# A change to a kernel

A Trainium2 kernel in raw Bass. Each change is traced through the code before it is run; then its result is given, and at the end why.

## The inputs

From the reference program:

~~~python
D_MODEL = 2048
BATCH = 1
SEQ = 256
DEPTH = 2
N_EVEN = (DEPTH + 1) // 2
N_ODD = DEPTH // 2
A_HEAD_DIM = 64
A_HEADS = D_MODEL // 128
A_KV_HEADS = A_HEADS // 8
A_WIDTH = A_HEADS * A_HEAD_DIM
A_KV_WIDTH = A_KV_HEADS * A_HEAD_DIM
WINDOW = 128
A_BLOCK = 128
ROPE_THETA = 10000.0
B_HEAD_DIM = 128
B_HEADS = (D_MODEL // 2) // B_HEAD_DIM
B_WIDTH = B_HEADS * B_HEAD_DIM
B_CHUNK = 16
LB_FLOOR = 1e-30
C_HEAD_DIM = 128
C_HEADS = D_MODEL // C_HEAD_DIM
C_WIDTH = C_HEADS * C_HEAD_DIM
C_BLOCK = 128
EVEN_SPLITS = [A_WIDTH, A_KV_WIDTH, A_KV_WIDTH, A_WIDTH, B_WIDTH, B_WIDTH, B_WIDTH, B_WIDTH]
EVEN_IN = sum(EVEN_SPLITS)
EVEN_MIX = A_WIDTH + B_WIDTH
ODD_IN = 4 * C_WIDTH
EPS = 1e-6
HEAD_DIM = 128
N_HEADS = D_MODEL // HEAD_DIM
BRANCH_WIDTH = N_HEADS * HEAD_DIM
DSWA_PATTERNS = ((128, 1), (512, 4), (2048, 16))
N_GROUPS = 3
DSWA_QBLOCK = 128
MOBA_BLOCK = 256
MOBA_TOPK = 3
MOBA_QCHUNK = 16
N_MIXERS = 2
N_A = (DEPTH + 1) // 2
N_B = DEPTH // 2
NEG = -1e30
def setup_inputs(seed=0):
    out = dict(first_inputs(seed))
    for name, value in second_inputs(seed + 1).items():
        if name != "x":
            out[name + "_2"] = value
    return out
def setup_inputs(seed=0):
    import zlib
    import numpy as np
    out = dict(_drawn_inputs(seed))
    spreads = {}
    factors = {'ln_even': 4.323,
     'q_norm_a': 8.0,
     'k_norm_a': 8.0,
     'sinks_a': 8.0,
     'g_norm_b': 6.285,
     'ln_odd': 5.235,
     'norm_w_2': 8.0,
     'mod_b_2': 5.685,
     'final_norm_w_2': 2.843}
    for name, (base, spread) in spreads.items():
        noise = np.random.default_rng([zlib.crc32(name.encode()), seed]).standard_normal(out[name].shape)
        drawn = base * np.exp(spread * noise) if base else spread * noise
        out[name] = __import__('jax').numpy.asarray(drawn.astype(out[name].dtype))
    for name, factor in factors.items():
        out[name] = (out[name] * factor).astype(out[name].dtype)
    return out
~~~

## The kernel

This version passes the check below. Parts that the changes do not touch are left out, as marked.

~~~python
from contextlib import ExitStack
from dataclasses import dataclass, field
import numpy as np
import concourse.bass as bass
from concourse import mybir
F32 = mybir.dt.float32
F32R = mybir.dt.float32r
U32 = mybir.dt.uint32
ALU = mybir.AluOpType
ACT = mybir.ActivationFunctionType
AXIS_X = mybir.AxisListType.X
P = 128
SEQ = 256
TILES = SEQ // P
D = 2048
KT = D // P
CHUNK = 512
UNIT_K = 2
UNIT = UNIT_K * CHUNK
PAIRS = KT // UNIT_K
H_RING = PAIRS + 1
HPC = CHUNK // P
EPS = 1e-6
LAYERS = 4
A_DIM, A_HEADS, A_KV = 64, 16, 2
B_HEADS = 8
HEADS = 16
LB_FLOOR = 1e-30
LN_SHIFT = 50
NEG = -1e30
RAW_N, SPLIT_N, SLOT_N = 5, 4, 12
AHEAD = 3
HEAD_PAIRS = 2
FIRST = 1024
FOLD = 32
WIDE_K, WIDE = 2 * UNIT_K, CHUNK // 2
QUAD = 4
TURN = UNIT // QUAD
AQ, AK, AV, AG = 0, 1024, 1152, 1280
BQ, BF, BI, BG = 2304, 3328, 4352, 5376
C_IDENT, C_ONES, C_EPS, C_FIXED = 0, P, 2 * P, 2 * P + 1
E_LEVEL, E_WINDOW, E_COS, E_SIN, E_TABLES = 0, 7 * P, 9 * P, 9 * P + 64, 10 * P
E_QK_NORM, E_G_NORM, E_ALL = 10 * P, 11 * P, 12 * P
M_STICK, M_TRI, M_ODD = 0, 3 * P, 4 * P
M_DIL, M_MOBA, M_SECOND = 0, 8 * P, 10 * P
MASK_W = max(M_ODD, M_SECOND)
LEVELS = [1, 2, 4, 8, 16, 32, 64]
FAR = 1e30
SLOPES = [float(np.exp2(np.float32(-8.0) * np.float32(i) / np.float32(HEADS))) for i in range(1, HEADS + 1)]
V_LN_EVEN, V_NORM, V_C, V_LB, V_LN_ODD = 0, KT, 3 * KT, 4 * KT, 4 * KT + B_HEADS
V_ROWS = 5 * KT + B_HEADS
EXP_LN = "natural_log_exp_and_others"
# ... lines 53 to 89 left out
    def __init__(self, engine):
        self.engine, self.seen = engine, {}
    def wait_ge(self, sem, n):
        if n > self.seen.get(sem.name, 0):
            self.seen[sem.name] = n
            self.engine.wait_ge(sem, n)
class Steps:
    def __init__(self, sem):
        self.sem, self.n = sem, 0
    def one(self):
        self.n += 1
        return 1
class Tables:
    def __init__(self, act):
        self.act, self.held = act, None
    def exp_ln(self):
        if self.held != EXP_LN:
            self.act.preload_act_table_set(EXP_LN)
            self.held = EXP_LN
    def other(self):
        self.held = None
def up(a, s):
    return a.rearrange("p (b two s) -> p b two s", two=2, s=s)[:, :, 1, :]
def down(a, s):
    return a.rearrange("p (b two s) -> p b two s", two=2, s=s)[:, :, 0, :]
def columns(c):
    return slice(c * CHUNK, (c + 1) * CHUNK)
# ... lines 117 to 164 left out
    stage: int = 0
    part: int = 0
    third: int = 0
    k: int = 0
    half: int = 0
    n: int = 0
    banks: tuple = ()
    t_banks: tuple = ()
    o_bank: int = 0
    chunk: object = None
    unit: object = None
    before: dict = field(default_factory=dict)
    h_free: int = 0
    ready: int = 0
    fine: int = 0
    dve_n: int = 0
    act_n: int = 0
@dataclass
class Use:
    sem: object
    count: int
ORDER = ["rows", "squares", "split", "mod_start", "mod", "unit", "evac", "turn", "resid", "sum", "row", "gate", "mod_fold", "mod_cols",
         "xn", "hin", "pv", "av", "ho", "ho_copy", "ho_sum", "ho_norm", "ho_scale", "ex", "zp", "wm", "tr", "rc", "hout", "mod_gate", "hg_mm", "hg_cross", "keysT", "queryT", "kT_copy", "qT_copy",
         "qk", "z", "rot", "rot_norm", "dup", "hg_soft", "hg_decay", "hg_exp", "small", "rows2", "masks", "final_row", "weigh", "final"]
class Plan:
    def __init__(self):
        self.units = []
        self.chunks = []
        self.slots = {}
        self.slot_of = {}
        self.ready = {}
        self.fetches = []
    def at(self, slot, kind, **fields):
        item = fields.pop("item", None) or Item(**fields)
        self.slots.setdefault(slot, []).append((kind, item))
        return item
    def chunk(self, layer, phase, w, col0, form, to, **fields):
        c = Chunk(len(self.chunks), layer, phase, w, col0, form, to, **fields)
        self.chunks.append(c)
        return c
    def run(self, chunk, pairs=range(PAIRS)):
        for i, pair in enumerate(pairs):
            self.units.append(Unit(len(self.units), chunk, pair, pair * UNIT_K, i == 0, i == PAIRS - 1))
        chunk.last = len(self.units) - 1
    def wide(self, layer, phase, w, col0, **fields):
        return [self.chunk(layer, phase, w, col0 + part * WIDE, "wide", "slot", width=WIDE, unit_k=WIDE_K, part=part, **fields)
                for part in range(2)]
    def run_wide(self, chunks):
        for c in chunks:
            for i in range(KT // WIDE_K):
                self.units.append(Unit(len(self.units), c, 2 * i + 1, i * WIDE_K, i == 0, i == KT // WIDE_K - 1))
            c.last = len(self.units) - 1
# ... lines 217 to 234 left out
def out_projection(plan, layer, w, order):
    cs = []
    for c in range(D // CHUNK):
        ch = plan.chunk(layer, 2 * layer + 1, w, c * CHUNK, "token", "resid", col=c * CHUNK)
        plan.run(ch, order)
        cs.append(ch)
    return cs
def window_items(plan, group, start, step):
    for n in range(16):
        s = int(start + n * step)
        it = plan.at(s, "qk", layer=0, group=group, head=group * 8 + n // 2, tile=n % 2, banks=(0,), t_banks=(1,), o_bank=2)
        plan.at(s + 1, "ex", item=it)
        plan.at(s + 2, "tr", item=it)
        plan.at(s + 3, "pv", item=it)
    return s + 3
def hgrn_items(plan, group, start, step):
    for stage, after in enumerate((0, 1, 3, 4, 6)):
        plan.at(start + after, "hg_soft", group=group, stage=stage)
    for stage, after in ((0, 2), (2, 4), (3, 7)):
# ... lines 254 to 256 left out
        at = int(s + 1 + n * step)
# ... lines 258 to 266 left out
        it = plan.at(h, "ho", group=group, tile=tile, banks=(3,))
        for j, kind in enumerate(("ho_copy", "ho_sum", "ho_norm", "ho_scale")):
            plan.at(h + (1, 2, 2, 3)[j], kind, item=it)
    return h + 3
def soft_items(plan, layer, group, start, step):
    for n in range(HPC * TILES):
        s = int(start + n * step)
        split = layer == 2
        it = plan.at(s, "qk", layer=layer, group=group, head=group * HPC + n // 2, tile=n % 2,
                     banks=(n % 2,), t_banks=(2,) if split else (2 + n % 2,), o_bank=3 if split else 2 + n % 2)
        plan.at(s + 1, "ex", item=it)
        plan.at(s + 2, "tr", item=it)
        plan.at(s + (4 if split else 3), "pv", item=it)
    return s + (4 if split else 3)
def stick_items(plan, group, start, step):
    for n in range(HPC):
        s = int(start + n * step)
        it = plan.at(s, "z", layer=1, group=group, head=group * HPC + n, banks=(n % 2,), t_banks=(2,), o_bank=3)
        plan.at(s + 1, "zp", item=it)
        plan.at(s + 3, "rc", item=it)
        plan.at(s + 4, "wm", item=it)
        plan.at(s + 6, "av", item=it)
    return s + 6
def gates(plan, chunks, done):
    slots = [max(ch.last, after) + 1 for ch, after in zip(chunks, done)]
    order = sorted(range(len(chunks)), key=lambda i: slots[i])
    for n, i in enumerate(order):
        chunks[i].gate_n = 4 * chunks[i].layer + n + 1
        plan.at(slots[i], "gate", layer=chunks[i].layer, chunk=chunks[i])
    return slots
def halves(plan, layer, outs, gated, out_order, boundary, h):
    first = min(u.n for u in plan.units if u.chunk.phase == 2 * layer)
    last_in = {u.pair: u.n for u in plan.units if u.chunk.phase == 2 * layer}
    last_out = {u.pair: u.n for u in plan.units if u.chunk.phase == 2 * layer + 1}
    for p in range(PAIRS):
        m = len(h["last"])
        free = h["last"][m - H_RING] + 1 if m >= H_RING else 0
        slot = boundary + 0.1 + 0.2 * p if p < HEAD_PAIRS else first + p - HEAD_PAIRS
        if layer == 1:
            slot = max(free, first - PAIRS + 2) if p < PAIRS - 2 else first + p - PAIRS + 3
        it = plan.at(slot, "hin", layer=layer, pair=p, n=m, banks=(m % 4,), h_free=free)
        if p == 0 and layer != 1:
            it.fine = max(layer, 1)
            it.banks = (m % 4, (m + 2) % 4)
            plan.units[first].fine = it.fine
        if layer >= 2:
            plan.at(boundary if p < HEAD_PAIRS else boundary + 0.2 if p == HEAD_PAIRS else slot - 1, "xn", item=it)
        h["index"][2 * layer, p] = m
        h["last"].append(last_in[p])
    ready = {}
    for i, ch in enumerate(outs):
        for j in range(2):
            ready[ch.col // 256 + j] = (gated[i], ch.gate_n)
    before = 0
    for p in out_order:
        m = len(h["last"])
        free = h["last"][m - H_RING] + 1 if m >= H_RING else 0
        slot = max(ready[p][0] + 2, free, before + 1)
        before = slot
        assert slot < min(u.n for u in plan.units if u.chunk.phase == 2 * layer + 1 and u.pair == p), (layer, p, slot)
        plan.at(slot, "hout", layer=layer, pair=p, n=m, banks=(2 + m % 2,), h_free=free,
                ready=ready[p][1])
        h["index"][2 * layer + 1, p] = m
        h["last"].append(last_out[p])
def modulation(plan, j, lo, hi):
    layer, third = divmod(j, 3)
    plan.at(lo - 3, "mod_start", third=j, ready=lo - 3)
    for i in range(2 * KT):
        slot = lo + (hi - lo) * i // (2 * KT)
# ... lines 336 to 341 left out
        for part in range(4):
            plan.at(slot + 1 + part, "mod_gate", third=j, layer=layer, part=part, banks=(3,))
def make_plan(t, s):
    plan = Plan()
# ... lines 346 to 351 left out
    it = plan.at(kv.last + 1, "rot", group=2, stage=0)
# ... lines 353 to 356 left out
    it = plan.at(kv.last + 7, "keysT", banks=(0,))
# ... lines 358 to 365 left out
        it = plan.at(r, "rot", group=g, stage=0)
# ... lines 367 to 369 left out
        for part in range(2):
# ... lines 371 to 479 left out
        slot = u.n - AHEAD
        if slot < 0:
            slot = -1 + 0.2 * u.n
        elif slot in ends[1:]:
# ... lines 484 to 487 left out
def number(plan, s, h):
    out_n = {"slot": 0, "resid": 0, "feature": 0}
    plan.chunks.sort(key=lambda c: c.last)
# ... lines 491 to 511 left out
                c.psum_sem, c.psum_n = (s.evac_done if b.to == "slot" else s.x_done), b.out_n
    held = {}
    count = {}
    def use(it, kind, banks, sem, n):
        it.before[kind] = [held[b] for b in banks if b in held]
        for b in banks:
            held[b] = Use(sem, n)
    order = sorted(plan.slots)
    walk = []
    for slot in order:
        walk += sorted(plan.slots[slot], key=lambda w: ORDER.index(w[0]))
    plan.walk = walk
    for kind, it in walk:
        n = count[kind] = count.get(kind, 0) + 1
        if kind in ("hin", "hout"):
            assert it.n == count.get("half", 0), (kind, it.layer, it.pair, it.n, count)
            count["half"] = it.n + 1
        if kind == "rows":
            use(it, kind, (3,), s.vec_ready, 1)
        elif kind == "rows2":
            use(it, kind, it.banks, s.vec_ready, 2)
        elif kind == "row":
            use(it, kind, it.banks, s.row_ready, n)
        elif kind == "xn":
            it.dve_n = count["xn_dve"] = count.get("xn_dve", 0) + (it.pair < HEAD_PAIRS)
            it.act_n = count["xn_act"] = count.get("xn_act", 0) + (it.pair != 1)
        elif kind == "hin":
            if it.layer >= 2:
                it.ready = count["val"] = count.get("val", 0) + 1
            use(it, kind, it.banks, s.h_done, it.n + 1)
        elif kind == "hout":
            use(it, kind, it.banks, s.h_done, it.n + 1)
        elif kind == "qk":
            it.n = n - 1
            use(it, kind, it.banks, s.masked, n)
        elif kind == "tr":
            assert it.n == n - 1
            use(it, kind, it.t_banks, s.prob_t, n)
        elif kind == "pv":
            assert it.n == n - 1
            use(it, kind, (it.o_bank,), s.pv_out, n)
        elif kind == "z":
            it.n = n - 1
            use(it, kind, it.banks, s.logsig, n)
        elif kind == "rc":
            use(it, kind, it.t_banks, s.rc_read, n)
        elif kind == "av":
            use(it, kind, (it.o_bank,), s.av_out, n)
        elif kind == "keysT":
            use(it, kind, it.banks, s.keys_t, 1)
        elif kind == "queryT":
# ... lines 563 to 584 left out
    plan.h_index = h["index"]
    ring = [None] * RAW_N
    for kind, it in walk:
# ... lines 588 to 594 left out
    plan.raw = {}
    for j, (u, it, _) in enumerate(plan.fetches):
        key = ("unit", u.n) if u else ("mod", it.n)
        plan.raw[key] = (j % RAW_N, j // RAW_N + 1)
class Memory:
    def __init__(self, nc, ctx):
        def sb(name, shape, dt=F32):
            return ctx.enter_context(nc.sbuf_tensor(name, shape, dt))
# ... lines 603 to 617 left out
        self.mod_vec = sb("mod_vec", [P, 2 * KT])
        sums = sb("sums", [P, D // FOLD])
        self.mod_fold = sums[:, :]
# ... lines 621 to 629 left out
        self.proj = [ctx.enter_context(nc.psum_tensor(f"proj{i}", [P, 2 * CHUNK], F32)) for i in range(2)]
        self.att = ctx.enter_context(nc.psum_tensor("att", [P, 4 * CHUNK], F32))
        self.rstd_diag = self.work_a[:, 0:TILES * P].rearrange("p (a n) -> p a n", a=TILES)
        self.ln_rows = self.work_b[:, 0:P]
        self.vec_rows = self.work_b[:, P:2 * P]
        self.rstd_row = self.gate_row[:, 3 * CHUNK:3 * CHUNK + SEQ]
        self.even_tables = self.gate_row
        self.qk_norm = self.gate_row[:, E_QK_NORM:E_QK_NORM + 2 * A_DIM]
        self.g_norm = self.gate_row[:, E_G_NORM:E_G_NORM + P]
        self.ident = self.fixed[:, C_IDENT:C_IDENT + P]
        self.ones = self.fixed[:, C_ONES:C_ONES + P]
        self.eps = self.fixed[:, C_EPS:C_EPS + 1]
        self.tri = self.masks[:, M_TRI:M_TRI + P]
        self.stick_mask = self.masks[:, M_STICK:M_STICK + 3 * P]
    def bank(self, b, lo=0, hi=CHUNK):
        return self.att[:, b * CHUNK + lo:b * CHUNK + hi]
    def halves(self, place):
        return self.h[:, place, :, 0, :], self.h[:, place, :, 1, :]
    def in_tiles(self, a):
        return a.rearrange("p (k a n) -> p k a n", k=UNIT_K, a=TILES)
    def in_order(self, h, layer):
        if layer == 2:
            return h.rearrange("p k (n a) -> p k a n", a=TILES)
        return h.rearrange("p k (a n) -> p k a n", a=TILES)
    def col(self, row):
        return self.vec[:, row:row + 1]
    def rstd(self, tile):
        return self.row_rstd[:, 1, tile:tile + 1]
    def query_rstd(self, tile):
        return self.row_rstd[:, 2, tile:tile + 1]
    def lb(self, i):
        return self.lb_vec[:, i * B_HEADS:(i + 1) * B_HEADS]
    def half(self, c):
        return self.feature(c.slot)[:, 2 * c.part:2 * c.part + 2, :]
    def val(self, it):
        return self.slots[4][:, it.n % 2 * CHUNK:(it.n % 2 + 1) * CHUNK].rearrange("p (k n) -> p k n", k=UNIT_K)
    def token(self, i):
        return self.slots[i][:, :].rearrange("p (a n) -> p a n", a=TILES)
    def feature(self, i):
        return self.slots[i][:, :].rearrange("p (h n) -> p h n", h=HPC)
    def stationary(self, i, h, tile):
        return self.slots[i][:, :].rearrange("p (t h n) -> p t h n", t=TILES, h=HPC)[:, tile, h, :]
    def moving(self, i, h):
        return self.slots[i][:, :].rearrange("p (t h n) -> p t h n", t=TILES, h=HPC)[:, :, h, :]
    def turn_into(self, c, a):
        return self.slots[c.slot][:, :].rearrange("p (b a j) -> p b a j", a=QUAD, j=FOLD)[:, :, a, :]
    def keys(self):
        return self.slots[2][:, :].rearrange("p (g v n) -> p g v n", g=A_KV, v=2)
    def head_rstd(self, group):
        lo, n = ((0, 16), (16, 16), (0, 4))[group]
        return self.head_sums[:, :, lo:lo + n]
    def prob(self, it):
        if it.layer == 0:
            r = (it.n % 4) * 256
            total = (it.tile + 1) * P
            return self.mod_acc[:, r:r + total], self.mod_acc[:, 1024 + r:1024 + r + total]
        depth, total = (3, 4 * P) if it.layer == 2 else (4, (it.tile + 1) * P)
        r = (it.n % depth) * (1536 // depth)
        return self.work_a[:, r:r + total], self.work_b[:, r:r + total]
    def stick(self, it):
        r = (it.n % 2) * 768
        return (self.work_a[:, r:r + 384], self.work_a[:, r + 384:r + 768],
                self.work_b[:, r:r + 384], self.work_b[:, r + 384:r + 768])
    def stat(self, it):
        return [self.stats[:, it.n % 4, j:j + 1] for j in range(5)]
    def hgrn(self):
        return [self.slots[6 + j] for j in range(6)]
class Signals:
    def __init__(self, nc, ctx):
        def sem(name):
            return ctx.enter_context(nc.semaphore(name))
# ... lines 701 to 721 left out
        self.h_mm_first = sem("h_mm_first")
        self.h_hi_first = sem("h_hi_first")
        self.h_first = sem("h_first")
        self.val_first = sem("val_first")
        self.val_ready = sem("val_ready")
# ... lines 727 to 736 left out
        self.h_mm = sem("h_mm")
        self.h_hi = sem("h_hi")
        self.h_done = sem("h_done")
# ... lines 740 to 745 left out
        self.mod_vec_ready = sem("mod_vec_ready")
# ... lines 747 to 809 left out
def tensor_tail(pe, w, m, s, plan, c):
    for tile in range(TILES):
        o = m.proj[c.n % 2][:, tile * CHUNK:(tile + 1) * CHUNK]
        for u in plan.units[c.last - 1:c.last + 1]:
            w.wait_ge(s.lo_dve, u.n + 1)
            w.wait_ge(s.h_done, plan.h_index[c.phase, u.pair] + 1)
            place = plan.h_index[c.phase, u.pair] % H_RING
            h_hi, h_lo = m.halves(place)
# ... lines 818 to 827 left out
def tensor_unit(pe, w, m, s, plan, u):
# ... lines 829 to 837 left out
    if u.fine:
        w.wait_ge(s.h_first, u.fine)
    else:
        w.wait_ge(s.h_done, plan.h_index[c.phase, u.pair] + 1)
    if u.first and c.psum_sem is not None:
        w.wait_ge(c.psum_sem, c.psum_n)
    x_hi, x_lo = m.halves(plan.h_index[c.phase, u.pair] % H_RING)
    ring = u.n % SPLIT_N
    hi = m.w_hi[ring][:, 0:c.unit_k * c.width].rearrange("p (k n) -> p k n", k=c.unit_k)
    lo = m.w_lo[ring][:, 0:c.unit_k * c.width].rearrange("p (k n) -> p k n", k=c.unit_k)
# ... lines 848 to 862 left out
    for kk in range(c.unit_k):
        if u.fine and kk == 1:
            w.wait_ge(s.h_done, plan.h_index[c.phase, u.pair] + 1)
        start, stop = u.first and kk == 0, u.last and kk == c.unit_k - 1
        if c.form in ("token", "turn"):
# ... lines 868 to 891 left out
        pe.matmul(m.bank(it.banks[0], 0, keys), q, k, start=True, stop=True).then_inc(s.qk_done, 1)
# ... lines 893 to 899 left out
    for g, tiles, at in blocks:
# ... lines 901 to 946 left out
def tensor_hgrn(pe, w, m, s, plan, kind, it):
    F, Q, I, T, K, S = m.hgrn()
# ... lines 949 to 972 left out
    else:
        w.wait_ge(s.selected, 16 * (it.group + 1))
        w.wait_ge(s.cross_ready, it.group + 1)
        w.wait_ge(s.evac_done, plan.ready["i"][it.group].out_n)
        cross = m.work_b[:, 1024:1536]
        v = m.token(8)
# ... lines 979 to 985 left out
MOD_MM = (1, 2, 6, 7, 8, 12)
def tensor_program(pe, m, s, plan):
    w = Once(pe)
    for kind, it in plan.walk:
# ... lines 990 to 993 left out
        elif kind == "rows":
            w.wait_ge(s.const_landed, 16)
            w.wait_ge(s.ln_landed, 16)
            pe.transpose(m.bank(3, 0, KT), m.ln_rows[0:KT, :], m.ident[0:KT, 0:KT]).then_inc(s.rows_mm, 1)
        elif kind == "rows2":
            w.wait_ge(s.rows_landed, 64)
# ... lines 1000 to 1007 left out
        elif kind == "hin":
# ... lines 1009 to 1018 left out
            for j in range(UNIT_K):
# ... lines 1020 to 1023 left out
                if it.fine and j == 0:
                    done.then_inc(s.h_mm_first, 1)
            done.then_inc(s.h_mm, 1)
        elif kind == "hout":
            w.wait_ge(s.gated, it.ready)
            for j in range(UNIT_K):
                k = it.pair * UNIT_K + j
                for tile in range(TILES):
                    at = j * SEQ + tile * P
                    done = pe.transpose(m.bank(it.banks[0], at, at + P), m.mixed[:, tile, k * P:(k + 1) * P], m.ident)
            done.then_inc(s.h_mm, 1)
        elif kind == "qk":
            tensor_qk(pe, w, m, s, plan, it)
# ... lines 1037 to 1045 left out
        elif kind in ("z", "rc", "av"):
            tensor_stick(pe, w, m, s, plan, kind, it)
        elif kind in ("hg_mm", "hg_cross", "ho"):
# ... lines 1049 to 1066 left out
        elif kind == "mod_cols":
            w.wait_ge(s.mod_folded, 2 * it.n)
            pe.matmul(m.bank(3, 0, D // FOLD), m.fold_ones, m.mod_fold, start=True, stop=True).then_inc(s.mod_mm, 1)
        elif kind == "mod_gate":
            w.wait_ge(s.mod_done, 2 * KT * (it.third + 1))
            pe.matmul(m.bank(it.banks[0]), m.ones, m.mod_acc[:, columns(it.part)], start=True, stop=True).then_inc(s.mod_mm, 1)
def scalar_hgrn(act, w, m, s, plan, kind, it, own, tables):
    if kind in ("hg_soft", "hg_exp"):
        tables.exp_ln()
    F, Q, I, T, K, S = m.hgrn()
    g = it.group
    if kind == "hg_soft" and it.stage == 0:
        w.wait_ge(s.hg_abs, 2 * g + 1)
        act.activation(T[:, :], T[:, :], ACT.Exp, scale=-1.0).then_inc(s.hg_texp, 1)
    elif kind == "hg_soft" and it.stage in (1, 4):
        n = 2 * g + (1 if it.stage == 1 else 2)
        w.wait_ge(s.hg_texp, n)
        act.activation(T[:, :], T[:, :], ACT.Ln, bias=1.0).then_inc(s.hg_log, 1)
    elif kind == "hg_soft" and it.stage == 2:
        w.wait_ge(s.hg_soft, 2 * g + 1)
        act.activation(K[:, :], K[:, :], ACT.Exp, scale=-1.0).then_inc(s.hg_kexp, 1)
        w.wait_ge(s.hg_soft, 2 * g + 2)
        w.wait_ge(s.lb_ready, 1)
# ... lines 1090 to 1093 left out
    elif kind == "hg_soft" and it.stage == 3:
        w.wait_ge(s.hg_abs, 2 * g + 2)
        act.activation(T[:, :], T[:, :], ACT.Exp, scale=-1.0).then_inc(s.hg_texp, 1)
    elif kind == "hg_exp":
        size = (LEVELS + [P])[it.stage]
# ... lines 1099 to 1108 left out
    elif kind == "hg_cross":
        w.wait_ge(s.cross_mm, g + 1)
        act.activation(m.work_b[:, 1024:1536], m.bank(3), ACT.Copy).then_inc(s.cross_ready, 1)
    elif kind == "ho_copy":
        n = 2 * g + it.tile + 1
        half = slice(it.tile * CHUNK, (it.tile + 1) * CHUNK)
        w.wait_ge(s.ho_mm, n)
        act.activation(Q[:, half], m.bank(3), ACT.Copy)
        act.activation(S[:, half], m.bank(3), ACT.Square, scale=float(P) ** -0.5).then_inc(s.ho_sq, 1)
def scalar_program(act, m, s, plan, t, out):
    w = Once(act)
    tables = Tables(act)
    own = Steps(s.act_step)
    act.dma_start(m.ln_rows[0:KT, :], t["ln_even"].rearrange("l (k p) -> (l k) p", p=P)).then_inc(s.ln_landed, 16)
    at = 0
    for name, n in (("norm_w_2", 2 * KT), ("c_2", KT), ("lower_bounds", B_HEADS), ("ln_odd", KT)):
        rows = t[name].rearrange("l (k p) -> (l k) p", p=P)
        act.dma_start(m.vec_rows[at:at + n, :], rows).then_inc(s.rows_landed, 16)
        at += n
    for kind, it in plan.walk:
        if kind == "split":
            u = it.unit
            i, use = plan.raw["unit", u.n]
            size = u.chunk.unit_k * u.chunk.width
            w.wait_ge(s.raw_landed[i], 16 * use)
            w.wait_ge(s.unit_done, u.n - SPLIT_N + 1)
            act.activation(m.w_hi[u.n % SPLIT_N][:, 0:size], m.raw[i][:, 0:size], ACT.Copy).then_inc(s.hi_ready, 1)
        elif kind == "evac" and (it.chunk.out_n or it.chunk.wide_n):
            c = it.chunk
# ... lines 1138 to 1147 left out
            if c.wide_n:
                sums = ps[:, :].rearrange("p (b two n) -> p b two n", two=2, n=SEQ)
                act.activation(m.half(c), sums[:, :, 1, :], ACT.Copy).then_inc(s.wide_half, 1)
            if c.feature_n and c.out_n:
                w.wait_ge(s.evac_feature, c.feature_n)
# ... lines 1153 to 1183 left out
        elif kind == "row":
            w.wait_ge(s.row_mm, it.layer + 1)
            act.activation(m.rstd_row, m.bank(it.banks[0], 0, SEQ), ACT.Copy).then_inc(s.row_ready, 1)
        elif kind == "hin" and it.layer < 2:
            hi = m.halves(it.n % H_RING)[0]
            w.wait_ge(s.vec_ready, it.layer + 1)
            if it.fine:
                w.wait_ge(s.h_mm_first, it.fine)
            w.wait_ge(s.unit_done, it.h_free)
            for j in range(UNIT_K):
                part = slice(j * SEQ, (j + 1) * SEQ)
                k = (V_LN_EVEN, V_LN_ODD)[it.layer] + it.pair * UNIT_K + j
                if j == 1 or not it.fine:
                    w.wait_ge(s.h_mm, it.n + 1)
                ps = m.bank(it.banks[j if it.fine else 0])
                done = act.activation(hi[:, j, :], ps[:, part], ACT.Copy, scale=m.col(k))
                if it.fine and j == 0:
                    done.then_inc(s.h_hi_first, 1)
            done.then_inc(s.h_hi, 1)
        elif kind == "xn" and it.pair != 1:
            w.wait_ge(s.rstd_ready, it.layer + 1)
            cols = slice(it.pair * UNIT_K * P, (it.pair + 1) * UNIT_K * P)
            for tile in range(TILES):
                if it.pair >= HEAD_PAIRS or tile == 1:
                    done = act.activation(m.mixed[:, tile, cols], m.x_res[:, tile, cols], ACT.Copy, scale=m.rstd(tile))
            done.then_inc(s.xn_act, 1)
        elif kind == "hin":
            hi, val = m.halves(it.n % H_RING)[0], m.val(it)
            w.wait_ge(s.unit_done, it.h_free)
            rest = 0
            if it.fine:
                rest = 1
                w.wait_ge(s.val_first, it.layer - 1)
                act.activation(hi[:, 0, :], val[:, 0, :], ACT.Copy).then_inc(s.h_hi_first, 1)
            w.wait_ge(s.val_ready, it.ready)
            act.activation(hi[:, rest:, :], val[:, rest:, :], ACT.Copy).then_inc(s.h_hi, 1)
        elif kind == "hout":
            w.wait_ge(s.h_mm, it.n + 1)
            w.wait_ge(s.unit_done, it.h_free)
            hi = m.halves(it.n % H_RING)[0]
            act.activation(m.in_order(hi, it.layer), m.in_tiles(m.bank(it.banks[0])), ACT.Copy).then_inc(s.h_hi, 1)
        elif kind == "ex":
            tables.exp_ln()
            prob = m.prob(it)[0]
            mx, negm, den, rden, es = m.stat(it)
            w.wait_ge(s.negm_ready, it.n + 1)
            if it.layer == 0:
                act.activation(es, m.sinks[:, it.head:it.head + 1], ACT.Exp, bias=negm)
                act.activation(prob, prob, ACT.Exp, bias=negm, accum_out=den).then_inc(s.exp_done, 1)
            else:
                act.activation(prob, prob, ACT.Exp, bias=negm, scale=float(P) ** -0.5, accum_out=den).then_inc(s.exp_done, 1)
        elif kind == "tr":
            prob_t = m.prob(it)[1]
            total = 4 * P if it.layer == 2 else (it.tile + 1) * P
            w.wait_ge(s.pt_done, it.n + 1)
            w.wait_ge(s.pv_done, ring_free(it))
            act.activation(prob_t, m.bank(it.t_banks[0], 0, total), ACT.Copy).then_inc(s.prob_t, 1)
        elif kind == "pv" and it.layer == 0:
            w.wait_ge(s.pv_done, it.n + 1)
            w.wait_ge(s.rden_ready, it.n + 1)
            act.activation(m.mixed[:, it.tile, it.head * A_DIM:(it.head + 1) * A_DIM],
                           m.bank(it.o_bank, it.group * A_DIM, (it.group + 1) * A_DIM), ACT.Copy,
                           scale=m.stat(it)[3]).then_inc(s.pv_out, 1)
        elif kind == "z":
            tables.exp_ln()
# ... lines 1249 to 1252 left out
            w.wait_ge(s.act_step, own.n)
            act.activation(soft, soft, ACT.Exp, scale=-1.0).then_inc(s.act_step, own.one())
            w.wait_ge(s.act_step, own.n)
            act.activation(soft, soft, ACT.Ln, bias=1.0).then_inc(s.z_soft, 1)
        elif kind == "rc":
            tables.exp_ln()
# ... lines 1259 to 1261 left out
        elif kind in ("hg_soft", "hg_exp", "hg_cross", "ho_copy"):
# ... lines 1263 to 1270 left out
        elif kind == "qT_copy":
            w.wait_ge(s.query_mm, 2 * it.group + it.part + 1)
            w.wait_ge(s.qk_done, 16 * it.group)
            act.activation(m.slots[5][:, columns(it.part)], m.bank(it.banks[0]), ACT.Copy).then_inc(s.query_t, 1)
        elif kind == "mod_gate":
            w.wait_ge(s.mod_mm, MOD_MM[it.third] - 3 + it.part)
            w.wait_ge(s.x_done, 12 if it.layer == 1 else 0)
            act.activation(m.gate_row[:, columns(it.part)], m.bank(it.banks[0]), ACT.Copy).then_inc(s.gate_part, 1)
        elif kind == "small":
            tables.other()
# ... lines 1281 to 1286 left out
            act.activation(m.lb(3), m.lb(1), ACT.Ln)
            act.activation(m.lb(2), m.lb(0), ACT.Ln, scale=float(2.0 ** LN_SHIFT)).then_inc(s.small_act, 1)
        elif kind == "final":
            w.wait_ge(s.rstd_ready, LAYERS + 1)
            for tile in range(TILES):
                act.activation(m.mixed[:, tile, 0:FIRST], m.mixed[:, tile, 0:FIRST], ACT.Copy,
                               scale=m.rstd(tile)).then_inc(s.final_act, 1)
            w.wait_ge(s.final_act, TILES)
            act.dma_start(out[0, P:2 * P, 0:FIRST], m.mixed[:, 1, 0:FIRST]).then_inc(s.out_landed, 16)
def ring_free(it):
    first, depth = {0: (0, 4), 2: (32, 3), 3: (64, 4)}[it.layer]
    return max(it.n - depth + 1, first)
def vector_softmax(dve, w, m, s, plan, kind, it, own):
# ... lines 1300 to 1335 left out
    elif it.layer:
# ... lines 1337 to 1339 left out
        dst = m.mixed[:, it.tile, it.head * P:(it.head + 1) * P]
        dve.tensor_scalar(dst, o, rden, None, ALU.mult).then_inc(s.pv_out, 1)
def vector_stick(dve, w, m, s, kind, it, own):
    n = it.n
    soft, plus, logsig, weights = m.stick(it)
    if kind == "zp":
# ... lines 1346 to 1349 left out
        dve.scalar_tensor_tensor(out=logsig, in0=z, scalar=0.0, in1=soft, op0=ALU.min,
                                 op1=ALU.subtract).then_inc(s.logsig, 1)
        w.wait_ge(s.dve_step, own.n)
        dve.tensor_tensor(plus, plus, m.stick_mask, ALU.mult).then_inc(s.plus_ready, 1)
    elif kind == "rc":
        w.wait_ge(s.rc_done, n + 1)
        w.wait_ge(s.logsig, n + 1)
        dve.tensor_tensor(weights, logsig, m.bank(it.t_banks[0], 0, 3 * P), ALU.subtract).then_inc(s.rc_read, 1)
    elif kind == "wm":
        w.wait_ge(s.w_exp, n + 1)
# ... lines 1360 to 1365 left out
def vector_rotate(dve, w, m, s, plan, it, own):
# ... lines 1367 to 1369 left out
    src = m.token(0 if keys else 3)
# ... lines 1371 to 1400 left out
    if keys or it.stage % 2 == 0:
# ... lines 1402 to 1414 left out
        w.wait_ge(s.dve_step, own.n)
        dve.tensor_tensor(o[:, :, low], o[:, :, low], t1, ALU.subtract).then_inc(s.dve_step, own.one())
        dve.tensor_tensor(o[:, :, high], a[:, :, high], cos, ALU.mult).then_inc(s.dve_step, own.one())
        dve.tensor_tensor(t2, a[:, :, low], sin, ALU.mult).then_inc(s.dve_step, own.one())
# ... lines 1419 to 1424 left out
def vector_hgrn(dve, w, m, s, plan, kind, it, own):
    F, Q, I, T, K, S = m.hgrn()
    g = it.group
    heads = [(slice(h * SEQ, (h + 1) * SEQ), g * HPC + h) for h in range(HPC)]
    if kind == "hg_soft" and it.stage == 0:
        w.wait_ge(s.evac_feature, plan.ready["f"][g].feature_n)
        w.wait_ge(s.hg_done, g)
        dve.scalar_tensor_tensor(out=T[:, :], in0=F[:, :], scalar=-1.0, in1=F[:, :], op0=ALU.mult,
                                 op1=ALU.max).then_inc(s.hg_abs, 1)
    elif kind == "hg_decay" and it.stage == 0:
# ... lines 1435 to 1438 left out
        dve.scalar_tensor_tensor(out=F[:, :], in0=F[:, :], scalar=0.0, in1=T[:, :], op0=ALU.min,
                                 op1=ALU.subtract).then_inc(s.hg_soft, 1)
    elif kind == "hg_decay" and it.stage == 2:
        w.wait_ge(s.lb_ready, 1)
# ... lines 1443 to 1471 left out
    elif kind == "hg_mm":
# ... lines 1473 to 1484 left out
        else:
            mask = m.ident.bitcast(U32).unsqueeze(1).to_broadcast([P, HPC, P])
            dst = half.rearrange("p (h n) -> p h n", h=HPC)
            src = m.bank(it.banks[0]).rearrange("p (h n) -> p h n", h=HPC)
        dve.copy_predicated(dst, mask, src).then_inc(s.selected, 1)
    elif kind == "ho_sum":
        n = 2 * g + it.tile + 1
# ... lines 1492 to 1508 left out
def vector_program(dve, m, s, plan):
# ... lines 1510 to 1512 left out
    for kind, it in plan.walk:
        if kind == "split":
# ... lines 1515 to 1519 left out
            dve.tensor_tensor(m.w_lo[ring][:, 0:size], m.raw[i][:, 0:size], m.w_hi[ring][:, 0:size].bitcast(F32),
                              ALU.subtract).then_inc(s.lo_dve, 1)
        elif kind == "rows":
            w.wait_ge(s.rows_mm, 1)
            dve.tensor_copy(m.vec[:, 0:KT], m.bank(3, 0, KT)).then_inc(s.vec_ready, 1)
        elif kind == "rows2":
            w.wait_ge(s.rows_mm, 2)
            dve.tensor_copy(m.vec[:, KT:V_ROWS], m.bank(3, 0, V_ROWS - KT)).then_inc(s.vec_ready, 1)
        elif kind == "evac" and it.chunk.turn_n:
            c = it.chunk
# ... lines 1530 to 1536 left out
            dve.transpose(m.stage[:, :].rearrange("p (g b j) -> p b g j", g=QUAD, j=FOLD),
                          src[:, :].rearrange(blocks, g=QUAD, j=FOLD)).then_inc(s.stage_full, 1)
        elif kind == "evac" and it.chunk.feature_n:
            c = it.chunk
# ... lines 1541 to 1557 left out
            row = m.rstd_row.unsqueeze(1).to_broadcast([P, HPC, SEQ])
            dve.tensor_tensor(m.feature(c.slot), src, row, ALU.mult).then_inc(s.evac_feature, 1)
        elif kind == "squares" or kind == "resid":
            if kind == "squares":
                w.wait_ge(s.x_landed[it.n], 16)
            else:
                c = it.chunk
                xs = m.x_res[:, :, columns(it.n)]
                src = m.proj[c.n % 2][:, :].rearrange("p (a n) -> p a n", a=TILES)
                w.wait_ge(s.unit_done, c.last + 1 if not c.tail else 0)
                if c.tail:
                    for tile in range(TILES):
# ... lines 1570 to 1580 left out
                        if tile == 0:
                            dve.tensor_tensor(xs[:, 0, :], xs[:, 0, :], part, ALU.add).then_inc(s.x_tail, 1)
                        else:
                            a, b = slice(0, CHUNK // 2), slice(CHUNK // 2, CHUNK)
                            dve.tensor_tensor(xs[:, 1, a], xs[:, 1, a], part[:, a], ALU.add).then_inc(s.x_tail, 1)
                            dve.tensor_tensor(xs[:, 1, b], xs[:, 1, b], part[:, b], ALU.add).then_inc(s.x_done, 1)
                elif it.layer < 2:
                    dve.tensor_tensor(xs, xs, src, ALU.add).then_inc(s.x_done, 1)
                else:
                    gate = m.gate_row[:, columns(it.n)].unsqueeze(1).to_broadcast([P, TILES, CHUNK])
                    w.wait_ge(s.gate_part, 4 * (it.layer - 1))
                    dve.tensor_tensor(m.token(2), src, gate, ALU.mult).then_inc(s.dve_step, own.one())
                    w.wait_ge(s.dve_step, own.n)
                    dve.tensor_tensor(xs, xs, m.token(2), ALU.add).then_inc(s.x_done, 1)
# ... lines 1595 to 1623 left out
        elif kind == "hin":
            place = it.n % H_RING
            hi, lo = m.halves(place)
            banks = [m.bank(it.banks[j if it.fine else 0]) for j in range(UNIT_K)]
            parts = [(slice(j * SEQ, (j + 1) * SEQ), it.pair * UNIT_K + j) for j in range(UNIT_K)]
            if it.layer < 2:
                row = (V_LN_EVEN, V_LN_ODD)[it.layer]
                w.wait_ge(s.vec_ready, it.layer + 1)
                for j, (part, k) in enumerate(parts):
                    if it.fine and j == 0:
                        w.wait_ge(s.h_hi_first, it.fine)
                    else:
                        w.wait_ge(s.h_hi, it.n + 1)
                    done = dve.scalar_tensor_tensor(out=lo[:, j, :], in0=banks[j][:, part], scalar=m.col(row + k),
                                                    in1=hi[:, j, :].bitcast(F32), op0=ALU.mult, op1=ALU.subtract)
                    if it.fine and j == 0:
                        done.then_inc(s.h_first, 1)
                done.then_inc(s.h_done, 1)
            else:
                val = m.val(it)
                w.wait_ge(s.mod_vec_ready, 2 * (it.layer - 1))
                for j, (part, k) in enumerate(parts):
                    if it.fine and j == 0:
                        w.wait_ge(s.h_mm_first, it.fine)
                    else:
                        w.wait_ge(s.h_mm, it.n + 1)
                    src = banks[j][:, part]
                    out = val[:, j, :]
                    if it.layer == 2:
                        src = src.rearrange("p (n a) -> p a n", a=TILES)
                        out = out.rearrange("p (a n) -> p a n", a=TILES)
                    done = dve.tensor_scalar(out, src, m.mod_vec[:, k:k + 1],
                                             m.mod_vec[:, KT + k:KT + k + 1], ALU.mult, ALU.add)
                    if it.fine and j == 0:
                        done.then_inc(s.val_first, 1)
                done.then_inc(s.val_ready, 1)
                if it.fine:
                    w.wait_ge(s.h_hi_first, it.fine)
                    w.wait_ge(s.val_first, it.layer - 1)
                    dve.tensor_tensor(lo[:, 0, :], val[:, 0, :], hi[:, 0, :].bitcast(F32), ALU.subtract).then_inc(s.h_first, 1)
                rest = 1 if it.fine else 0
                w.wait_ge(s.h_hi, it.n + 1)
                w.wait_ge(s.val_ready, it.ready)
                dve.tensor_tensor(lo[:, rest:, :], val[:, rest:, :], hi[:, rest:, :].bitcast(F32), ALU.subtract).then_inc(s.h_done, 1)
        elif kind == "hout":
            place = it.n % H_RING
            w.wait_ge(s.h_hi, it.n + 1)
            hi, lo = m.halves(place)
            dve.tensor_tensor(m.in_order(lo, it.layer), m.in_tiles(m.bank(it.banks[0])), m.in_order(hi, it.layer).bitcast(F32),
                              ALU.subtract).then_inc(s.h_done, 1)
        elif kind == "mod":
            i, use = plan.raw["mod", it.n]
            acc = m.mod_acc[:, it.half * UNIT:(it.half + 1) * UNIT]
            w.wait_ge(s.raw_landed[i], 16 * use)
            w.wait_ge(s.silu_ready, 1)
            w.wait_ge(s.bias_landed, 16 * (it.third + 1))
            w.wait_ge(s.mod_done, it.n - 1)
            dve.scalar_tensor_tensor(out=acc, in0=m.raw[i][:, :], scalar=m.col(V_C + it.k), in1=acc, op0=ALU.mult,
                                     op1=ALU.add).then_inc(s.mod_done, 1)
        elif kind == "mod_fold":
            if it.n == 1:
                w.wait_ge(s.const_landed, 16)
                dve.tensor_reduce(m.mod_fold[:, 0:FOLD], m.ident.rearrange("p (q f) -> p f q", f=FOLD), AXIS_X,
                                  ALU.add).then_inc(s.dve_step, own.one())
                w.wait_ge(s.dve_step, own.n)
# ... lines 1689 to 1691 left out
            turned = m.slots[11]
            w.wait_ge(s.mod_done, 2 * KT * (it.third + 1))
            w.wait_ge(s.mod_mm, MOD_MM[it.third] - 1)
            dve.transpose(turned[:, :], m.mod_acc[:, it.half * UNIT:(it.half + 1) * UNIT]).then_inc(s.dve_step, own.one())
# ... lines 1696 to 1699 left out
        elif kind == "mod_cols":
            sums = m.bank(3, 0, D // FOLD).rearrange("p (k q) -> p k q", q=P // FOLD)
            w.wait_ge(s.mod_mm, MOD_MM[it.third])
            for q in range(P // FOLD):
# ... lines 1704 to 1706 left out
                else:
                    row = V_NORM + it.layer * KT
                    done = dve.scalar_tensor_tensor(out=m.mod_vec[ps, 0:KT], in0=sums[ps, :, q], scalar=1.0,
                                                    in1=m.vec[ps, row:row + KT], op0=ALU.add, op1=ALU.mult)
            done.then_inc(s.mod_vec_ready, 1)
        elif kind == "gate":
            c = it.chunk
# ... lines 1714 to 1725 left out
        elif kind in ("qk", "tr", "pv"):
            vector_softmax(dve, w, m, s, plan, kind, it, own)
        elif kind in ("zp", "rc", "wm", "av"):
# ... lines 1729 to 1737 left out
        elif kind in ("hg_soft", "hg_decay", "hg_exp", "hg_mm", "ho_sum", "ho_scale"):
            vector_hgrn(dve, w, m, s, plan, kind, it, own)
        elif kind == "small":
            lb = m.vec[:, V_LB:V_LB + B_HEADS]
            w.wait_ge(s.vec_ready, 2)
            dve.tensor_tensor(m.lb(0), lb, lb, ALU.subtract).then_inc(s.small_dve, 1)
            w.wait_ge(s.small_act, 1)
            dve.reciprocal(m.lb(2), m.lb(1)).then_inc(s.dve_step, own.one())
            w.wait_ge(s.dve_step, own.n)
            dve.tensor_tensor(m.lb(3), m.lb(1), m.lb(2), ALU.mult).then_inc(s.dve_step, own.one())
            w.wait_ge(s.dve_step, own.n)
            dve.tensor_tensor(m.lb(4), m.lb(3), m.lb(3), ALU.subtract).then_inc(s.dve_step, own.one())
            w.wait_ge(s.dve_step, own.n)
            dve.tensor_scalar(m.lb(0), m.lb(4), LB_FLOOR, None, ALU.max).then_inc(s.dve_step, own.one())
            w.wait_ge(s.dve_step, own.n)
            dve.tensor_tensor(m.lb(5), m.lb(4), m.lb(0), ALU.subtract).then_inc(s.dve_step, own.one())
            dve.tensor_scalar(m.lb(1), m.lb(4), -1.0, 1.0, ALU.mult, ALU.add).then_inc(s.small_dve, 1)
            w.wait_ge(s.small_act, 2)
            dve.tensor_scalar(m.lb(2), m.lb(2), -LN_SHIFT * float(np.log(2.0)), None, ALU.add).then_inc(s.dve_step, own.one())
            w.wait_ge(s.dve_step, own.n)
            dve.tensor_tensor(m.lb(4), m.lb(3), m.lb(2), ALU.subtract).then_inc(s.lb_ready, 1)
        elif kind == "final":
            w.wait_ge(s.rstd_ready, LAYERS + 1)
# ... lines 1761 to 1768 left out
        elif kind == "weigh":
            row = m.mod_acc[:, columns(it.n)].unsqueeze(1).to_broadcast([P, TILES, CHUNK])
            w.wait_ge(s.final_landed, 16)
            w.wait_ge(s.x_done, 12 + it.n + 1)
            dve.tensor_tensor(m.mixed[:, :, columns(it.n)], m.x_res[:, :, columns(it.n)], row, ALU.mult).then_inc(s.weighed, 1)
def gpsimd_program(pool, m, s, plan, t):
    w = Once(pool)
# ... lines 1776 to 1787 left out
    F, Q, I, T, K, S = m.hgrn()
    for kind, it in plan.walk:
# ... lines 1790 to 1795 left out
        elif kind == "mod_start":
            w.wait_ge(s.pv_done, 32)
            w.wait_ge(s.unit_done, it.ready)
            if it.third:
                w.wait_ge(s.mod_mm, MOD_MM[it.third - 1])
# ... lines 1801 to 1852 left out
def sync_program(sp, m, s, plan, t, out):
# ... lines 1854 to 1857 left out
    for j, (u, mod, before) in enumerate(plan.fetches):
# ... lines 1859 to 1867 left out
        else:
# ... lines 1869 to 1871 left out
            dst = m.raw[i][:, :]
        sp.dma_start(dst, src).then_inc(s.raw_landed[i], 16)
    w.wait_ge(s.final_ready, 2)
    sp.dma_start(out[0, 0:P, FIRST:D], m.mixed[:, 0, FIRST:D]).then_inc(s.out_landed, 16)
# ... lines 1876 to 1884 left out
        plan = make_plan(t, s)
        block = ctx.enter_context(nc.Block())
        @block.sync
        def _(sp):
            sync_program(sp, m, s, plan, t, out)
        @block.tensor
        def _(pe):
            tensor_program(pe, m, s, plan)
        @block.scalar
        def _(act):
            scalar_program(act, m, s, plan, t, out)
        @block.vector
        def _(dve):
            vector_program(dve, m, s, plan)
        @block.gpsimd
        def _(pool):
            gpsimd_program(pool, m, s, plan, t)
_INS = ["x", "ln_even", "w_in_even", "q_norm_a", "k_norm_a", "sinks_a", "lower_bounds", "g_norm_b",
        "w_out_even", "ln_odd", "w_in_odd", "w_out_odd", "c_2", "norm_w_2", "mod_w_2", "mod_b_2",
        "a_w_in_2", "a_w_out_2", "b_w_in_2", "b_w_out_2", "final_norm_w_2"]
def kernel(**inputs):
# ... lines 1906 to 1910 left out
    for name, a in [(n, inputs[n]) for n in _INS] + [("fixed", fixed), ("even_tables", even), ("masks", masks)]:
        a = np.ascontiguousarray(a)
        arrays[f"in_{name}"] = a
        args[name] = nc.dram_tensor(f"in_{name}", a.shape, mybir.dt.from_np(a.dtype), kind="ExternalInput").ap()
    out = nc.dram_tensor("out_0", (1, SEQ, D), F32, kind="ExternalOutput").ap()
# ... lines 1916 to 1919 left out
~~~

## The check

Each version is built for the chip and then run in the instruction-level simulator with its race detector on. The run must end, and the outputs must be finite and agree with the reference within bounds. A version can fail by a data race, a semaphore race, a deadlock, NaN or inf, wrong values, a read of memory that it has not written, or a refusal by the build. The simulator fills memory that was never written with NaN and refuses most reads of bytes that still belong to an earlier tile.

## Change 1, to the kernel above

~~~diff
--- before.py
+++ after.py
@@ -183,7 +183,7 @@
 class Use:
     sem: object
     count: int
-ORDER = ["rows", "squares", "split", "mod_start", "mod", "unit", "evac", "turn", "resid", "sum", "row", "gate", "mod_fold", "mod_cols",
+ORDER = ["rows", "squares", "split", "hlo", "mod_start", "mod", "unit", "evac", "turn", "resid", "sum", "row", "gate", "mod_fold", "mod_cols",
          "xn", "hin", "pv", "av", "ho", "ho_copy", "ho_sum", "ho_norm", "ho_scale", "ex", "zp", "wm", "tr", "rc", "hout", "mod_gate", "hg_mm", "hg_cross", "keysT", "queryT", "kT_copy", "qT_copy",
          "qk", "z", "rot", "rot_norm", "dup", "hg_soft", "hg_decay", "hg_exp", "small", "rows2", "masks", "final_row", "weigh", "final"]
 class Plan:
@@ -304,6 +304,8 @@
         slot = boundary + 0.1 + 0.2 * p if p < HEAD_PAIRS else first + p - HEAD_PAIRS
         if layer == 1:
             slot = max(free, first - PAIRS + 2) if p < PAIRS - 2 else first + p - PAIRS + 3
+        elif layer >= 2 and p > HEAD_PAIRS:
+            slot -= 0.5
         it = plan.at(slot, "hin", layer=layer, pair=p, n=m, banks=(m % 4,), h_free=free)
         if p == 0 and layer != 1:
             it.fine = max(layer, 1)
@@ -311,6 +313,8 @@
             plan.units[first].fine = it.fine
         if layer >= 2:
             plan.at(boundary if p < HEAD_PAIRS else boundary + 0.2 if p == HEAD_PAIRS else slot - 1, "xn", item=it)
+        if layer >= 2 and p >= HEAD_PAIRS:
+            plan.at(slot + (0.5 if p > HEAD_PAIRS else 0.6), "hlo", item=it)
         h["index"][2 * layer, p] = m
         h["last"].append(last_in[p])
     ready = {}
@@ -538,7 +542,10 @@
         elif kind == "hin":
             if it.layer >= 2:
                 it.ready = count["val"] = count.get("val", 0) + 1
-            use(it, kind, it.banks, s.h_done, it.n + 1)
+            if it.layer >= 2 and not it.fine:
+                use(it, kind, it.banks, s.val_ready, it.ready)
+            else:
+                use(it, kind, it.banks, s.h_done, it.n + 1)
         elif kind == "hout":
             use(it, kind, it.banks, s.h_done, it.n + 1)
         elif kind == "qk":
@@ -651,6 +658,10 @@
         if layer == 2:
             return h.rearrange("p k (n a) -> p k a n", a=TILES)
         return h.rearrange("p k (a n) -> p k a n", a=TILES)
+    def tokens_in_order(self, src, out, layer):
+        if layer == 2:
+            return src.rearrange("p (n a) -> p a n", a=TILES), out.rearrange("p (a n) -> p a n", a=TILES)
+        return src, out
     def col(self, row):
         return self.vec[:, row:row + 1]
     def rstd(self, tile):
@@ -1210,13 +1221,20 @@
         elif kind == "hin":
             hi, val = m.halves(it.n % H_RING)[0], m.val(it)
             w.wait_ge(s.unit_done, it.h_free)
-            rest = 0
             if it.fine:
-                rest = 1
-                w.wait_ge(s.val_first, it.layer - 1)
-                act.activation(hi[:, 0, :], val[:, 0, :], ACT.Copy).then_inc(s.h_hi_first, 1)
-            w.wait_ge(s.val_ready, it.ready)
-            act.activation(hi[:, rest:, :], val[:, rest:, :], ACT.Copy).then_inc(s.h_hi, 1)
+                w.wait_ge(s.mod_vec_ready, 2 * (it.layer - 1))
+                for j in range(UNIT_K):
+                    k = it.pair * UNIT_K + j
+                    if j == 0:
+                        w.wait_ge(s.h_mm_first, it.fine)
+                    else:
+                        w.wait_ge(s.h_mm, it.n + 1)
+                    src, dst = m.tokens_in_order(m.bank(it.banks[j], j * SEQ, (j + 1) * SEQ), hi[:, j, :], it.layer)
+                    act.activation(dst, src, ACT.Identity, scale=m.mod_vec[:, k:k + 1],
+                                   bias=m.mod_vec[:, KT + k:KT + k + 1]).then_inc(s.h_hi_first if j == 0 else s.h_hi, 1)
+            else:
+                w.wait_ge(s.val_ready, it.ready)
+                act.activation(hi, val, ACT.Copy).then_inc(s.h_hi, 1)
         elif kind == "hout":
             w.wait_ge(s.h_mm, it.n + 1)
             w.wait_ge(s.unit_done, it.h_free)
@@ -1647,24 +1665,25 @@
                         w.wait_ge(s.h_mm_first, it.fine)
                     else:
                         w.wait_ge(s.h_mm, it.n + 1)
-                    src = banks[j][:, part]
-                    out = val[:, j, :]
-                    if it.layer == 2:
-                        src = src.rearrange("p (n a) -> p a n", a=TILES)
-                        out = out.rearrange("p (a n) -> p a n", a=TILES)
+                    src, out = m.tokens_in_order(banks[j][:, part], val[:, j, :], it.layer)
                     done = dve.tensor_scalar(out, src, m.mod_vec[:, k:k + 1],
                                              m.mod_vec[:, KT + k:KT + k + 1], ALU.mult, ALU.add)
                     if it.fine and j == 0:
                         done.then_inc(s.val_first, 1)
+                        w.wait_ge(s.val_first, it.layer - 1)
+                        w.wait_ge(s.h_hi_first, it.fine)
+                        dve.tensor_tensor(lo[:, 0, :], val[:, 0, :], hi[:, 0, :].bitcast(F32), ALU.subtract).then_inc(s.h_first, 1)
                 done.then_inc(s.val_ready, 1)
-                if it.fine:
-                    w.wait_ge(s.h_hi_first, it.fine)
-                    w.wait_ge(s.val_first, it.layer - 1)
-                    dve.tensor_tensor(lo[:, 0, :], val[:, 0, :], hi[:, 0, :].bitcast(F32), ALU.subtract).then_inc(s.h_first, 1)
-                rest = 1 if it.fine else 0
-                w.wait_ge(s.h_hi, it.n + 1)
-                w.wait_ge(s.val_ready, it.ready)
-                dve.tensor_tensor(lo[:, rest:, :], val[:, rest:, :], hi[:, rest:, :].bitcast(F32), ALU.subtract).then_inc(s.h_done, 1)
+                if it.pair < HEAD_PAIRS:
+                    rest = 1 if it.fine else 0
+                    w.wait_ge(s.h_hi, it.n + 1)
+                    w.wait_ge(s.val_ready, it.ready)
+                    dve.tensor_tensor(lo[:, rest:, :], val[:, rest:, :], hi[:, rest:, :].bitcast(F32), ALU.subtract).then_inc(s.h_done, 1)
+        elif kind == "hlo":
+            hi, lo = m.halves(it.n % H_RING)
+            w.wait_ge(s.h_hi, it.n + 1)
+            w.wait_ge(s.val_ready, it.ready)
+            dve.tensor_tensor(lo, m.val(it), hi.bitcast(F32), ALU.subtract).then_inc(s.h_done, 1)
         elif kind == "hout":
             place = it.n % H_RING
             w.wait_ge(s.h_hi, it.n + 1)
~~~

### Trace

1. The hunks in diff order.
   - `ORDER` gains `hlo` after `split`.
   - `halves` moves `hin` 0.5 earlier for layers 2 and 3 with p > 2. The `xn` at `slot - 1` moves with it. `hlo` items are added for p >= 2.
   - `number` releases non-fine `hin` banks of layers 2 and 3 on `val_ready` instead of `h_done`.
   - `Memory` gains `tokens_in_order`, a view helper.
   - Scalar `hin`, fine case: `hi` now comes from PSUM banks `it.banks[0]` and `it.banks[1]` with `mod_vec` as scale and bias, instead of from `val`.
   - Vector `hin`: the first-half `lo` moves inside the loop, and the second subtraction is kept only for pairs 0 and 1.
   - Vector `hlo`: writes `lo` from `val` and `hi`, and increments `h_done`.

2. Order in the walk. With first = f:
   - `hin` 2 is at f, `hin` 3 at f+0.5, `hlo` 2 at f+0.6, `hlo` 3 at f+1, `hin` 4 at f+1.5, `hlo` 4 at f+2.
   - The last pair has `hin` 7 at f+4.5 and `hlo` 7 at f+5.

   `hin` order stays 0..7, so `assert it.n == count.get("half", 0)` sees consecutive numbers within this layer. `h_done` increments come in order 0, 1 (inside `hin`), then 2..7 (in `hlo`), all from VectorE. `hlo` 2 precedes `hlo` 3, so the value n+1 still means pair n.

3. Is `val` overwritten too early? `val` has two halves, chosen by `it.n % 2`. `hin` 3 runs before `hlo` 2 but uses the other half. `hin` 4 takes pair 2's half at f+1.5, after `hlo` 2 at f+0.6. ScalarE's read of that half ended before `hlo` 2, which has `w.wait_ge(s.h_hi, it.n + 1)`. The VectorE read is ahead of the write on a strict FIFO queue, and `hlo` 3's waits lie between them. For pairs 0 and 2, `hin` 0's last subtraction increments `h_done`, and `hin` 2 comes after `hin` 1. Closed.

4. Bank release on `val_ready`. A non-fine `hin` reads its bank only in the two `dve.tensor_scalar` instructions; ScalarE reads `val`. `done.then_inc(s.val_ready, 1)` sits on the second instruction, and `it.ready` counts every `hin` of layers 2 and 3 in walk order, the fine ones included. The fine item still holds both its banks until `h_done`, which follows `h_hi`, so ScalarE's new reads are covered before TensorE rewrites them. Closed.

5. New ScalarE operands. `ACT.Identity` reads PSUM and takes `[P, 1]` scale and bias from SBUF. The Trainium skill's ScalarE page computes `func(scale * in + bias)`, permits pointer operands, and names identity among the cheap functions in every set. `mod_vec` is written by `mod_cols`, which ends with `mod_vec_ready`; the new wait for `2 * (it.layer - 1)` gives 2 for layer 2 and 4 for layer 3. A later layer's rewrite of `mod_vec` on VectorE is behind `h_hi`, which the fine path waits for. The layer 2 views are `p (n a) -> p a n` for the bank and `p (a n) -> p a n` for `hi`, 2 by 128 elements on each side. Values closed: `hi` differs from rounding `val` only in the last bits, and `lo = val - hi` absorbs that.

6. Can the fine path hang? VectorE does half 0, increments `val_first`, then waits for `h_hi_first`. ScalarE now needs only `unit_done`, `mod_vec_ready` and `h_mm_first` for that increment, none of which comes from a later VectorE item shown. ScalarE no longer waits for `val_first`. For half 1 both wait for `h_mm`, which TensorE posts for both halves in one item. `h_first` is posted before half 1 starts. No cycle appears in the printed lines.

7. Does anything order the two engines' reads of the fine banks? For layer 2, pair 0, let the banks be b and (b+2) % 4.
   - VectorE, half 0: `w.wait_ge(s.h_mm_first, it.fine)`, then `dve.tensor_scalar` reads `banks[0]`.
   - ScalarE, half 0: `w.wait_ge(s.h_mm_first, it.fine)`, then `act.activation` reads `m.bank(it.banks[0], 0, 256)`.

   Both touch columns 0 to 255 of the same 2 KiB bank on all 128 partitions. VectorE's wait on `h_hi_first` comes after its `tensor_scalar`, before the subtraction. ScalarE has no wait on `val_first` at all. Neither read waits for the other.

8. Half 1 repeats it. VectorE waits for `h_mm` and reads columns 256 to 511 of `banks[1]`. ScalarE, after its half 0, waits for the same `h_mm` and reads the same columns. VectorE's earlier `h_hi_first` wait only shows that ScalarE finished half 0, the point at which ScalarE can begin half 1. Again no edge exists between the reads. Layer 3 does the same with `it.fine` = 3.

9. Does a read against a read matter? The Trainium skill's PSUM page says two engines on one bank and quadrant collide, a ScalarE read with a VectorE read included, and that the hardware does not arbitrate. The old fine path was free of this because ScalarE read `val` after `val_first`. In `hin` of layers 0 and 1 and in `hout`, VectorE reads the bank only after `h_hi_first` or `h_hi`, so those reads are serialized. The new fine path has lost that ordering. This is a PSUM bank conflict.

10. Remaining places. `xn` for pair 3 moves from f to f-0.5; `boundary` is passed by code left out, so its exact relation to f cannot be formed. Its `act_n` is recounted in walk order, and it waits for `rstd_ready`. The ring: `hin` 3 at f+0.5 reuses a place whose last unit belongs to the previous layer, so `free` is at most f, and ScalarE waits for `unit_done` at `it.h_free`. `lo` is written after `h_hi` and so inherits that wait. TensorE reaches pair p's unit later than `hlo` p, behind `h_done`. These close as far as printed.

11. Weighing. The schedule, `val`, the bank counts and the semaphore order hold. The remaining fault is in the fine `hin` of layers 2 and 3: ScalarE and VectorE start on the same semaphore and read the same bank with nothing between them. It is met first in layer 2, pair 0, half 0, and the shared start makes overlap likely. The doubt is whether the check treats two reads of one bank as a conflict. The forecast is a data race in the form of a PSUM bank conflict.

Verdict before the run: it fails with a data race (chance of passing: 35 in 100).

### Result

The version failed with a data race.

~~~text
PsumBankConflict: PSUM bank conflict (core 0): Activation READ(att) and the earlier DVE READ(att) both use PSUM bank 4, partitions 0-31, and nothing orders them: the earlier instruction is DVE instruction #957 and engine Activation is only synchronized with DVE instructions through #954.
Prior Instruction I-20455 : DVE TensorScalarPtr wait:S[h_mm_first]>=2 out=[dt.float32@slot4_set:[[1024, 128], [1, 256]]] in=[dt.float32@att_set:[[2048, 128], [1, 2], [2, 128]], dt.float32@mod_vec_set:[[32, 128], [1, 1]], dt.float32@mod_vec_set+16:[[32, 128], [1, 1]]] op0=AluOpType.mult reverse0=False op1=AluOpType.add reverse1=False apply_transpose=False is_tensor_scalar_addr=False is_scalar_tensor_tensor=False is_tensor_tensor_scan=False negate_second_output=False  update:S[val_first]++1
Current Instruction I-16434 : ACT Activation wait:S[h_mm_first]>=2 out=[dt.float32r@h_set+5120:[[9216, 128], [1, 256]]] in=[dt.float32@att_set:[[2048, 128], [1, 2], [2, 128]], dt.float32@mod_vec_set+16:[[32, 128], [1, 1]], dt.float32@mod_vec_set:[[32, 128], [1, 1]], 0] func=ActivationFunctionType.Identity  update:S[h_hi_first]++1
~~~

## Trying a fix

Step 7 found it: DVE I-20455 (#957) and Activation I-16434 are layer 2's half-0 reads, both on `h_mm_first` 2; Activation is ordered only through #954. ScalarE must wait for `val_first`, and for `val_ready` at step 8's half 1. The `lo` order stays.

~~~diff
--- before.py
+++ after.py
@@ -1228,6 +1228,8 @@
                     if j == 0:
                         w.wait_ge(s.h_mm_first, it.fine)
+                        w.wait_ge(s.val_first, it.layer - 1)
                     else:
                         w.wait_ge(s.h_mm, it.n + 1)
+                        w.wait_ge(s.val_ready, it.ready)
                     src, dst = m.tokens_in_order(m.bank(it.banks[j], j * SEQ, (j + 1) * SEQ), hi[:, j, :], it.layer)
                     act.activation(dst, src, ACT.Identity, scale=m.mod_vec[:, k:k + 1],
~~~

Each ScalarE read now follows the VectorE read of its bank. No cycle arises: VectorE posts `val_first` before it waits for `h_hi_first`, and `val_ready` before `h_hi`. The `val_first` counts are 1 and 2, and `it.ready` counts the fine items. The risk left is a fault in the moved `xn`, `hin` and `hlo` items, which the first message could have hidden; their printed order closes, so a pass is likely. Chance of passing: 86 in 100.

The patched version failed with a data race.

~~~text
RaceCondition: Single-core race (core 0)
WRITE(slot4) without proper synchronization with prior op READ(slot4) which is DVE instruction #963, but this WRITE is only synchronized with DVE instructions through #962.
Prior Instruction I-20473 : DVE TensorTensor wait:S[val_ready]>=2 out=[dt.float32r@h_set+6400:[[9216, 128], [512, 2], [1, 256]]] in=[dt.float32@slot4_set+512:[[1024, 128], [1, 512]], dt.float32@h_set+6144:[[9216, 128], [512, 2], [1, 256]]] op=AluOpType.subtract  update:S[h_done]++1
[cut]
~~~

### A second try, on top of the first

The bank conflict is gone; a race it hid now shows. The prior READ, #963, is pair 1's `lo` subtraction in layer 2: `slot4_set+512` is the odd half of `val`, `val_ready` 2 its count. The WRITE's line is cut; likely it is `hin` 3's `tensor_scalar`, synchronized through #962, the `val_ready` 2 producer. Before the change, `hin` 2's subtraction waited for `val_ready` 3, posted after #963. Moved to `hlo` 2, that wait now follows `hin` 3. `hin` 4 has the same slip: `hlo` 3's `val_ready` 4 precedes `hlo` 2's read. From `hin` 5 on, `hlo`'s wait covers it. Each `hin` must see the subtraction of n-2 complete: `h_done` at `it.n - 1`, placed before the first write to `val`.

~~~diff
--- before.py
+++ after.py
@@ -1662,4 +1662,5 @@
             else:
                 val = m.val(it)
+                w.wait_ge(s.h_done, it.n - 1)
                 w.wait_ge(s.mod_vec_ready, 2 * (it.layer - 1))
                 for j, (part, k) in enumerate(parts):
~~~

Before `hin` 3 the increments for pairs 0 and 1 are issued, and before `hin` 4 that of `hlo` 2, so `it.n - 1` is always reachable from earlier VectorE work. For pairs 0 and 1 the count lies in the past. Both unprotected overwrites then close, and no other engine enters the wait. What remains is a later fault among the moved items, in layer 2 or 3, or a hazard in left-out lines; neither is visible. Chance of passing: 87 in 100.

The patched version passed the check.

The pass bears out both patches; the patched version was not run on a chip. It cures both faults. What it gives up is ScalarE's independent start from PSUM: each fine read now follows VectorE's. "their printed order closes" is false: `hin` 3 overwrote pair 1's half unprotected. That the cut WRITE is `hin` 3's follows from the walk order, not from a printed line. No message shows the half 1 conflict or the `hin` 4 overwrite; both are read from the code. The `h_done` wait also stands before `hin` 5 on, where `hlo` already covers the overwrite.

## Why change 1 failed

The Trainium skill's PSUM page gives the first rule: two engines on one bank and quadrant must be ordered, a read against a read included. Before the change, `val_first` and `val_ready` protected these lines, since ScalarE read only `val` in SBUF.

The second rule is the check's: a write by a VectorE compute instruction must be synchronized with the completion of an earlier VectorE compute instruction's read of the same bytes, and place in VectorE's queue does not supply that. Each half of `val` is reused two items later. Before the change, each `hin` made its own subtraction, and the `val_ready` wait ahead of that subtraction also showed the previous item's subtraction complete. With `hlo` split off, and `hin` 3 ahead of `hlo` 2, that wait no longer stands between pair 1's read and `hin` 3's write. Before `hin` 4 a `val_ready` wait still stands, but the increment it counts was posted before `hlo` 2's read.

The output on a chip would be at risk if the bank reads overlap: the page reports an error and mostly wrong data for colliding readers.

The trace in hindsight. The forecast was right. Steps 7 and 9 decided it: a shared `h_mm_first` start, no `val_first` wait in ScalarE, and reads counting as a collision. The result settles step 11's doubt, whether "the check treats two reads of one bank as a conflict": it does. Step 3's "Closed" is false, as the first try's run shows. The step notes that `hin` 3 uses the other half but never asks what orders it after pair 1's subtraction. For `hin` 4 it says "`hlo` 3's waits lie between them", which is true, but those waits (`h_hi` and `val_ready` for pair 3) follow from `hin` 3, which stands before `hlo` 2, so they do not show `hlo` 2 complete. The close rests on queue order, which the check did not accept for `slot4`. The patched version adds the wait on `h_done` for both. Step 11's "The schedule, `val`, the bank counts and the semaphore order hold" is therefore too wide for `val`. Step 8's half 1 and layer 3 cases were not reached by the first message. Step 10 rests partly on left-out `boundary`.

To carry over. When a change makes ScalarE read a PSUM bank that VectorE also reads in the same quadrant, look for a wait that orders the two reads; a common wait on the TensorE semaphore orders each against the matmul and not against the other. When a change moves an instruction later in its own engine's queue, also look for what its waits had ordered: a reused buffer may need a new wait on the last reader's completion.
